# A change to a kernel

A Trainium2 kernel in Tile. Each change is traced through the code before it is run; then its result is given, and at the end why.

## The inputs

From the reference program:

~~~python
D_MODEL = 1024
BATCH = 1
SEQ = 1024
DEPTH = 1
HEAD_DIM = 64
HEADS_PER_GROUP = 4
DILATED_GROUPS = ((128, 1), (512, 4), (2048, 16))
N_GROUPS = len(DILATED_GROUPS)
N_ATTN_HEADS = N_GROUPS * HEADS_PER_GROUP
ATTN_WIDTH = N_ATTN_HEADS * HEAD_DIM
ATTN_OUT_WIDTH = HEADS_PER_GROUP * HEAD_DIM
ROT_DIM = HEAD_DIM // 4
ROPE_THETA = 500000.0
BLOCK = 128
POOL_WINDOWS = (2, 4, 8, 16)
POOL_GROUP_WIDTH = 128
POOL_WIDTH = len(POOL_WINDOWS) * POOL_GROUP_WIDTH
N_BRANCHES = 2
IN_WIDTH = 3 * ATTN_WIDTH + POOL_WIDTH + N_BRANCHES * D_MODEL
D_FF = 2816
RMS_EPS = 1e-6
kernel_name = "hybrid_dilated_attn_pool_macaron_block"
_drawn_inputs = setup_inputs
def setup_inputs(seed: int = 0) -> dict:
    key = jax.random.key(seed)
    ks = jax.random.split(key, 20)
    f32 = jnp.float32
    def nrm(k, shape, fan_in):
        return jax.random.normal(k, shape, f32) * (fan_in ** -0.5)
    def gain(k, shape):
        return 1.0 + 0.02 * jax.random.normal(k, shape, f32)
    L = DEPTH
    return {
        "x": jax.random.normal(ks[0], (BATCH, SEQ, D_MODEL), f32),
        "ffn1_norm": gain(ks[1], (L, D_MODEL)),
        "ffn1_w1": nrm(ks[2], (L, D_MODEL, D_FF), D_MODEL),
        "ffn1_w3": nrm(ks[3], (L, D_MODEL, D_FF), D_MODEL),
        "ffn1_w2": nrm(ks[4], (L, D_FF, D_MODEL), D_FF),
        "mix_norm": gain(ks[5], (L, D_MODEL)),
        "w_in": nrm(ks[6], (L, D_MODEL, IN_WIDTH), D_MODEL),
        "w_branch_attn": nrm(ks[7], (L, ATTN_OUT_WIDTH, D_MODEL), ATTN_OUT_WIDTH),
        "w_branch_pool": nrm(ks[8], (L, POOL_WIDTH, D_MODEL), POOL_WIDTH),
        "pool_w": nrm(ks[9], (L, len(POOL_WINDOWS), POOL_GROUP_WIDTH, POOL_GROUP_WIDTH), POOL_GROUP_WIDTH),
        "pool_scale": gain(ks[10], (L, POOL_WIDTH)),
        "w_out": nrm(ks[11], (L, D_MODEL, D_MODEL), D_MODEL),
        "ffn2_norm": gain(ks[12], (L, D_MODEL)),
        "ffn2_w1": nrm(ks[13], (L, D_MODEL, D_FF), D_MODEL),
        "ffn2_w3": nrm(ks[14], (L, D_MODEL, D_FF), D_MODEL),
        "ffn2_w2": nrm(ks[15], (L, D_FF, D_MODEL), D_FF),
        "final_norm": gain(ks[16], (D_MODEL,)),
    }
def setup_inputs(seed=0):
    import zlib
    import numpy as np
    out = dict(_drawn_inputs(seed))
    spreads = {}
    factors = {'ffn1_norm': 6.117,
     'mix_norm': 5.766,
     'pool_scale': 17.093,
     'ffn2_norm': 24.269,
     'final_norm': 8.19}
    for name, (base, spread) in spreads.items():
        noise = np.random.default_rng([zlib.crc32(name.encode()), seed]).standard_normal(out[name].shape)
        drawn = base * np.exp(spread * noise) if base else spread * noise
        out[name] = __import__('jax').numpy.asarray(drawn.astype(out[name].dtype))
    for name, factor in factors.items():
        out[name] = (out[name] * factor).astype(out[name].dtype)
    return out
~~~

## The kernel

This version passes the check below. Parts that the changes do not touch are left out, as marked.

~~~python
import math
from contextlib import ExitStack
import numpy as np
import concourse.bass as bass
import concourse.tile as tile
from concourse import mybir
from concourse._compat import with_exitstack
F32 = mybir.dt.float32
F32R = mybir.dt.float32r
AF = mybir.ActivationFunctionType
OP = mybir.AluOpType
AX = mybir.AxisListType
P = 128
S = 1024
D = 1024
NT = S // P
KT = D // P
DFF = 2816
NFT = DFF // P
EPS = 1e-6
HALF = 512
# ... lines 22 to 36 left out
class Stream:
    def __init__(self, nc, pool):
        self.nc, self.pool = nc, pool
        self.pieces, self.tiles = [], {}
        self.depth = self.n_loaded = self.n_used = self.n_back = self.end = 0
# ... lines 42 to 46 left out
    def load(self):
        while self.n_loaded < self.end and self.room():
# ... lines 49 to 72 left out
NPAIR = NFT // 2
PAIRS = [slice(j, min(j + 2, NPAIR)) for j in range(0, NPAIR, 2)]
# ... lines 75 to 87 left out
MIX = []
# ... lines 89 to 93 left out
AHEAD = 4
# ... lines 95 to 127 left out
):
    nc = tc.nc
    ve, ac, gp, pe = nc.vector, nc.scalar, nc.gpsimd, nc.tensor
# ... lines 131 to 133 left out
    keep = ctx.enter_context(sbuf("keep", "right"))
# ... lines 135 to 140 left out
        return keep.tile([P, 1024], F32, tag="tmp", bufs=TMP_BUFS, name=name)
    def row(name):
        return keep.tile([P, 1024], F32, tag="raw", bufs=RAW_BUFS, name=name)
    def h_tile(name):
        return keep.tile([P, D], F32, tag="h", bufs=NT, name=name)
# ... lines 146 to 158 left out
    def load_gain(src, name):
        t = keep.tile([P, D], F32, tag="gain", bufs=1, name=f"gain_{name}")
# ... lines 161 to 164 left out
    def ffn_pieces(w1, w3, w2, ahead):
        order = [(j, w, i) for j in range(NPAIR) for w in (w1, w3) for i in range(2)]
        order.sort(key=lambda o: (o[2], o[0]) if o[0] < ahead else (2,))
        spare = lambda j, i: (h_tile,) if ahead == 3 and (j, i) == (0, 1) else ()
        raws.pieces += [(w[2 * j + i], (1024,), *spare(j, i)) for j, w, i in order]
        by = w2.rearrange("(j o p) c -> o p j c", o=2, p=P)
# ... lines 171 to 207 left out
    raws.end = len(raws.pieces)
# ... lines 209 to 212 left out
        ac.activation(out, h[t], AF.Square, accum_out=inv[t][:, 0:1])
    def inverse(t):
        st = inv[t]
        ve.tensor_scalar(st[:, 0:1], st[:, 0:1], 1.0 / D, EPS, op0=OP.mult, op1=OP.add)
        gp.tensor_tensor(st[:, 1:2], st[:, 0:1], mhalf, op=OP.pow)
    def scaled(t, out, gain):
        ve.scalar_tensor_tensor(out, h[t], inv.pop(t)[:, 1:2], gain, op0=OP.mult, op1=OP.mult)
    def norm_rows(t, gain, name, alloc=row):
# ... lines 221 to 223 left out
        scaled(t, y, gain)
        return y
    SUMS = ("t4", "b22", "b11", "t2", "b21", "t3", "t1")
    LOWS, HIGHS = slice(0, HALF), slice(HALF, S)
    def sums_of_x(pool, name, order, **kw):
        return {
            s: tuple(pool.tile([P, 4, HALF], F32R, name=f"x{part}_{s}_{name}", **kw) for part in ("hi", "lo"))
            for s in order
        }
    class Sevens:
        def __init__(self, name, X, fw, fs=None):
# ... lines 235 to 237 left out
            self.norm = None
            self.led = {}
        def half_tile(self, tag, n):
            return self.fs.tile([P, HALF], F32, tag=tag, bufs=4, name=f"{tag}_{self.name}{n}")
        def split(self, src, n, eng=None):
            w = self.fw.tile([P, 2, HALF], F32R, tag="wc", bufs=4, name=f"wc_{self.name}{n}")
            ac.activation(w[:, 0], src, AF.Copy)
# ... lines 245 to 248 left out
        def product(self, p, w, x, start=True):
            hi, lo = self.X[x]
            order = [(k, q) for q in self.terms for k in range(4)]
            for n, (k, q) in enumerate(order):
# ... lines 253 to 255 left out
    ORDER = (1, 6, 2, 7, 5, 4, 3)
    class Quad:
        def __init__(self, sv, n):
            self.sv, self.n = sv, n
# ... lines 260 to 265 left out
        def operand(self, m, eng=None):
            if m in self.w:
                return
            self.summed(m)
            self.w[m] = self.sv.split(self.src.pop(m), f"{self.n}{m}", eng)
        def summed(self, m, whole=True, eng=ve):
# ... lines 272 to 277 left out
            n, half_tile = self.n, self.sv.half_tile
# ... lines 279 to 284 left out
            elif m == 6:
                if self.s1 is None:
                    self.s1 = half_tile("s", f"{n}1")
                    ve.tensor_tensor(self.s1, a21, a22, op=OP.add)
                if not whole:
# ... lines 290 to 302 left out
        def run(self, m, back=True):
            if m not in self.w:
                self.operand(m)
            w, n = self.w.pop(m), self.n
            x = {1: "b11", 2: "b21", 3: "b22", 4: "t4", 5: "t1", 6: "t2", 7: "t3"}[m]
            key = {1: "x", 2: "x", 5: "v", 3: "v"}.get(m, m)
            first = key not in self.bank
            if first:
                self.bank[key] = bank("mm" if key in ("x", "v") else "acc", f"u_{self.sv.name}{n}{m}")
            self.sv.product(self.bank[key], w, x, start=first)
# ... lines 313 to 315 left out
    class Rows:
        def __init__(self, X, what, src, t, tag="acc", p=None, eng=ac):
            q = t % 4
            self.hi, self.lo = (v[:, :, q * P:(q + 1) * P] for v in X[what])
            p = self.flat = bank(tag, f"x_{what}_{t}") if p is None else p
# ... lines 321 to 323 left out
            if eng is ac:
                ac.activation(self.hi, self.p, AF.Copy)
# ... lines 326 to 329 left out
        def keep(self, dst):
            ac.activation(dst.rearrange("p (k q) -> p k q", k=4), self.p, AF.Copy)
    class Parts:
# ... lines 333 to 338 left out
        def higher(self):
            ac.activation(self.hi, self.src, AF.Copy)
        def lower(self, eng=ve):
            eng.tensor_tensor(self.lo, self.src, self.hi.bitcast(F32), op=OP.subtract)
    class Entry:
        def __init__(self, sv, todo, low, more):
            self.sv, self.todo, self.low, self.more = sv, todo, low, more
            self.banks = {}
        def operand(self, i):
            if i < len(self.todo):
                self.todo[i][0].operand(self.todo[i][1], gp)
        def out(self, i):
            self.todo[i][2](self.todo[i][1], self.banks.pop(i))
        def product(self, i):
            self.banks[i] = self.todo[i][0].run(self.todo[i][1])
        def run(self, high, after, first=0):
            X = self.sv.X
            def scaled_rows(t):
                return high(t, 1)
            def first_less(p12, t):
                t1 = h[t][:, LOWS]
                ve.tensor_tensor(t1, p12, self.low[t - 4][:, LOWS], op=OP.subtract)
                return t1
            def second(s, t1, t2):
                ve.tensor_tensor(t2, s.flat, t1, op=OP.subtract)
            def third(t2, p, t):
                ve.tensor_tensor(p, t2, self.low[t - 4][:, LOWS], op=OP.subtract)
            def fourth(t2, t):
                t4 = t2 if t == 7 else self.sv.half_tile("s", f"t4_{t}") if t == 5 else h[t][:, HIGHS]
                ve.tensor_tensor(t4, t2, self.low[t - 4][:, HIGHS], op=OP.subtract)
# ... lines 369 to 375 left out
            def turned_rows(y, t, tag="acc"):
                return Rows(X, "b22", y[:, HIGHS], t, tag)
            y = scaled_rows(4)
            self.operand(first + 2)
            r4 = {}
            def take_fourth(t2, t):
                r4[t] = Parts(X, "t4", fourth(t2, t), t, False)
            for t in range(4, NT - 1):
# ... lines 384 to 386 left out
                high(t + 1, 0)
# ... lines 388 to 391 left out
                t2 = bank("acc", f"x_t2_{t}")
                s.lower()
                second(s, t1, t2)
# ... lines 395 to 399 left out
                r2 = Parts(X, "t2", t2, t)
                r1 = Parts(X, "t1", t1, t)
                third(t2, p12, t)
                r1.lower(gp)
                self.operand(k + 2)
# ... lines 405 to 408 left out
                r3 = Parts(X, "t3", p12, t)
                r3.lower()
                if t < 6:
                    take_fourth(t2, t)
                after(t)
                self.operand(i + 4)
# ... lines 415 to 422 left out
            before, t2 = t2, bank("acc", f"x_t2_{t}")
            second(s, t1, t2)
            r2 = Parts(X, "t2", t2, t)
            self.more(0)
            third(t2, p12, t)
            r2.lower()
            r3 = Parts(X, "t3", p12, t)
# ... lines 430 to 437 left out
            take_fourth(t2, t)
# ... lines 439 to 444 left out
    class Pair:
        def __init__(self, sv, j, sums, early=False, u2=None):
            self.sv, self.j, self.sums = sv, j, sums
            self.place_of = [tmp, h_tile if early else tmp]
            self.u2 = u2 or (lambda n: sv.half_tile("u", n))
            self.y = []
            self.A, self.B = Quad(sv, f"{j}a"), Quad(sv, f"{j}b")
            self.u = {}
            self.led = sv.led.get(j)
            self.order = ORDER if self.led is None else (2, *(m for m in ORDER if m not in (1, 2)))
            self.late = []
        def fetch_a(self):
            if self.led is not None:
                nc.sync.dma_start(self.place(0, slice(HALF, S)), self.led[0])
        def fetch_b(self):
            if self.led is not None:
                self.u[2] = self.u2(f"{self.j}2")
                nc.sync.dma_start(self.u[2], self.led[1])
        def place(self, row, cols):
            while len(self.y) <= row:
                self.y.append(self.place_of[len(self.y)](f"y_{self.sv.name}{self.j}_{len(self.y)}"))
            return self.y[row][:, cols]
        def a(self, m):
            self.a_out(m, self.A.run(m))
        def b(self, m):
            self.b_out(m, self.B.run(m))
        def a_out(self, m, p):
# ... lines 472 to 474 left out
            if m == 1:
                ac.activation(u2, p, AF.Copy)
            elif m == 6:
                ve.tensor_tensor(u2, p, u2, op=OP.add)
            elif m == 2:
                c = self.place(0, lows)
                if self.led is not None:
                    ve.tensor_tensor(c, p, u2, op=OP.add)
                    self.lit(c, lows)
                elif self.sv.norm is not None:
                    ve.tensor_tensor(c, p, self.sv.norm[:, lows], op=OP.mult)
# ... lines 486 to 494 left out
            elif m == 4:
                u3 = self.place(1, lows)
                ve.scalar_tensor_tensor(u3, p, -1.0, u3, op0=OP.mult, op1=OP.add)
# ... lines 498 to 502 left out
        def functions(self, cs=None):
            if cs is None:
# ... lines 505 to 507 left out
        def lit(self, c, cols):
            if self.sv.norm is not None:
                gp.tensor_tensor(c, c, self.sv.norm[:, cols], op=OP.mult)
# ... lines 511 to 513 left out
        def b_out(self, m, p):
# ... lines 515 to 517 left out
            if m == 1:
                u[2] = self.u2(f"{j}2")
                ac.activation(u[2], p, AF.Copy)
            elif m == 6:
                ve.tensor_tensor(u[2], p, u[2], op=OP.add)
            elif m == 2:
                c = self.place(0, lows)
                if self.led is not None:
                    u[3] = self.sv.half_tile("u", f"{j}3")
                    ve.tensor_tensor(u[3], p, u[2], op=OP.add)
                    p = u[3]
                ve.tensor_tensor(c, p, c, op=OP.mult)
            elif m == 7:
                if 3 not in u:
                    u[3] = self.sv.half_tile("u", f"{j}3")
                ve.tensor_tensor(u[3], p, u[2], op=OP.add)
            elif m == 5:
                c = self.sv.half_tile("u", f"{j}4")
                ve.tensor_tensor(c, p, u[3], op=OP.add)
                d = self.place(1, highs)
                ve.tensor_tensor(d, d, c, op=OP.mult)
            elif m == 4:
                ve.scalar_tensor_tensor(u[3], p, -1.0, u[3], op0=OP.mult, op1=OP.add)
                d = self.place(1, lows)
                ve.tensor_tensor(d, d, u[3], op=OP.mult)
            else:
                ve.tensor_tensor(u[2], p, u[2], op=OP.add)
                d = self.place(0, highs)
                ve.tensor_tensor(d, d, u[2], op=OP.mult)
            self.functions(late)
        def finish(self, place=None):
            for _ in self.parts(place):
                pass
        def parts(self, place=None, apart=False):
            j, y = self.j, self.y
            lows, highs = slice(0, HALF), slice(HALF, S)
            a11, a21, a12, a22 = (y[0][:, lows], y[0][:, highs], y[1][:, lows], y[1][:, highs])
            def spill(m, src):
                nc.sync.dma_start(self.sums[m][j // 2][:, j % 2, :], src)
            both = (place or row)(f"gb_{self.sv.name}{j}")
            spill(2, a11)
            spill(3, a22)
            ve.tensor_tensor(both, y[0], y[1], op=OP.add)
            spill(4, both[:, lows])
            spill(1, both[:, highs])
            yield
            e = both[:, lows] if place else self.sv.half_tile("u", f"{j}5")
            sums = ((6, a12, a12, a22, OP.subtract), (5, a21, a21, a11, OP.subtract), (0, e, a11, a22, OP.add))
            for m, to, a, b, how in sums:
                if m == 0 and place:
                    yield
                ve.tensor_tensor(to, a, b, op=how)
                spill(m, to)
# ... lines 571 to 616 stand in the diff
                end = Pair(sv, NPAIR - 1, sums)
                for m in ORDER[:2]:
                    end.A.operand(m)
# ... lines 620 to 625 stand in the diff
            n = len(items)
            res = []
            for k, (w, m, out) in enumerate(items):
                if k + 2 < n:
                    items[k + 2][0].operand(items[k + 2][1])
                if k == 7:
                    d.load(0, tmp)
                    d.load(1, row)
                if k == n - 4:
                    d.sums_w(0)
                if k == n - 2:
                    raws.back(2)
                    d.sums_w(1)
                res.append(w.run(m, k < n - 1))
                if k == n - 1:
                    d.dp = room()
                    d.load(2)
                    d.begin(0)
                if k > 0:
                    items[k - 1][2](items[k - 1][1], res[k - 1])
            d.begin(1)
            end.b_out(ORDER[-1], res[-1])
        return d
    def spilled(name):
        return [
            [dram.tile([P, js.stop - js.start, HALF], F32, name=f"gs_{name}{m}_{js.start}") for js in PAIRS]
            for m in range(7)
        ]
    class Down:
        def __init__(self, name, sums, half_tile, pair):
            self.name, self.sums, self.half_tile = name, sums, half_tile
            self.parts = pair.parts(self.place)
            self.steps = [(m, s) for m in range(len(DOWN)) for s in range(len(PAIRS))]
            self.held, self.g, self.ops, self.banks = {}, {}, {}, {}
            self.n_lo = 0
            self.last_shared = len(self.steps) - (2 if name == "f1" else len(PAIRS))
            self.right, self.apart = {}, set()
# ... lines 663 to 672 left out
        def load(self, i, alloc=None):
# ... lines 674 to 676 left out
            nc.sync.dma_start(g, self.sums[DOWN[m].left][s])
            self.g[i] = g
        def split(self, side, srcs, n):
# ... lines 680 to 686 left out
            for src in srcs:
                n = src.shape[1]
                c = slice(at, at + n)
                ac.activation(hi[:, c], src, AF.Copy)
                for q in range(n if eng is gp else 1):
                    o = slice(q, q + 1) if eng is gp else slice(0, n)
# ... lines 693 to 724 left out
        def multiply(self, i, t):
# ... lines 726 to 730 left out
            for j in range(size):
                first, last = s == 0 and j == 0, s == len(PAIRS) - 1 and j == size - 1
                for q, (l, r) in enumerate(three(tuple(v[:, j, ts] for v in a), tuple(v[:, j, :] for v in w))):
                    pe.matmul(self.banks[m][t], l, r, start=(first and q == 0), stop=(last and q == 2))
        def add(self, m, t):
            for (th, n), sign in DOWN[m].to:
                hs = h[4 * th + t][:, n * HALF:(n + 1) * HALF]
                by = 0.5 * sign
                if self.halves is not None:
                    by = self.halves[sign][:, 4 * th + t:4 * th + t + 1]
                ve.scalar_tensor_tensor(hs, self.banks[m][t], by, hs, op0=OP.mult, op1=OP.add)
        def run(self, pool, after, tick=None):
# ... lines 743 to 747 left out
            for i, (m, s) in enumerate(self.steps):
# ... lines 749 to 757 left out
                ahead = tick is None and m == len(DOWN) - 1 and i + 2 < n
# ... lines 759 to 766 left out
                if m == len(DOWN) - 1 and tick is None:
                    raws.depth = max(3, len(PAIRS) + 1 - s)
                if i == 1:
                    next(self.parts, None)
# ... lines 771 to 777 left out
                if i in (0, 2):
                    next(self.parts, None)
                if tick is not None:
# ... lines 781 to 794 left out
    norm = keep.tile([P, S], F32, tag="gain", bufs=1, name="norm_ffn1")
    LED = (4, 5)
    led_dram = [dram.tile([P, HALF], F32, name=f"led{q}") for q in range(4)]
# ... lines 798 to 801 left out
    def xt(th, k):
        return turned_x[th, k // 2].rearrange("p (k c) -> p k c", k=2)[:, k % 2]
# ... lines 804 to 809 left out
    def load_all():
# ... lines 811 to 817 left out
        def led_weight(q):
            led_in.append(sv1.half_tile("s", f"led{q}"))
# ... lines 820 to 835 left out
        features(1, 1)
        load_rows(0, 1)
        weight(0, HIGHS)
        load_rows(2, 3)
        for j in (1, 2, 3):
            weight(j, HIGHS)
        more(6)
        load_rows(4, 5, 6, 7)
    def pre_run(sv, todo, first, low):
        return Entry(sv, [(*((q.A, m, q.a_out), (q.B, m, q.b_out))[k],) for q, m in todo for k in range(2)], low,
                     lambda n, part=0: first.A.summed(6, part > 1, gp) if part else first.A.operand((6, 7, 5, 4)[n], gp))
    def begin_up1():
        load_all()
        sv1.norm = norm
        idle = bank("mm", "idle")
        for _ in range(13):
            pe.matmul(idle[:, :P], ones, ones, start=True, stop=True)
        ve.memset(fours, -0.5)
        ve.tensor_scalar(less, gain1, -1.0, None, op0=OP.mult)
        pairs = [Pair(sv1, j, sums, True, (lambda n: u2_last[:, :HALF]) if j == 2 else None) for j in range(3)]
        quads = [q for p in pairs for q in (p.A, p.B)]
        outs = [f for p in pairs for f in (p.a_out, p.b_out)]
        def gain(k):
            return gain1[:, k:k + 1]
        def part(what, k, n):
            return X[what][n][:, k % 4]
        def high(what, k, src, by=None, eng=ac):
            if eng is ac:
                ac.activation(part(what, k, 0), src, AF.Copy, **({} if by is None else {"scale": by}))
            else:
                ve.tensor_scalar(part(what, k, 0), src, by, None, op0=OP.mult)
        def low(what, k, src, by=None, eng=ve):
            hi, lo = part(what, k, 0).bitcast(F32), part(what, k, 1)
            if by is None:
                eng.tensor_tensor(lo, src, hi, op=OP.subtract)
            else:
                ve.scalar_tensor_tensor(lo, src, by, hi, op0=OP.mult, op1=OP.subtract)
# ... lines 873 to 885 stand in the diff
            ve.scalar_tensor_tensor(xt(0, k + 4), xt(0, k + 4), less[:, k + 4:k + 5], t2[k],
                                    op0=OP.mult, op1=OP.add)
        def led_high(q):
            led_w[q] = fp.tile([P, 2, HALF], F32R, tag="wc", bufs=4, name=f"wc_led{q}")
            ac.activation(led_w[q][:, 0], led_in[q], AF.Copy)
            gp.tensor_tensor(led_w[q][:, 1], led_in[q], led_w[q][:, 0].bitcast(F32), op=OP.subtract)
        def led_run(q):
            led_p[q] = bank("acc", f"u_led{q}")
            sv1.product(led_p[q], led_w.pop(q), "b11")
        def led_out(q):
            ac.activation(led_in[q], led_p.pop(q), AF.Copy)
            nc.sync.dma_start(led_dram[q], led_in[q])
            sv1.led.setdefault(LED[q // 2], [None, None])[q % 2] = led_dram[q]
        led_w, led_p = {}, {}
        def squares_of_x(t):
            ac.activation(rows_of_x[t], rows_of_x[t], AF.Square, accum_out=means[:, t:t + 1])
        def inverses(b):
            c = slice(4 * b, 4 * b + 4)
            ve.tensor_scalar(means[:, c], means[:, c], 1.0 / D, EPS, op0=OP.mult, op1=OP.add)
            gp.tensor_tensor(roots[:, c], means[:, c], fours, op=OP.pow)
        def spread(b, p=None):
            p = p or bank("acc", f"norm{b}")
            for k in range(4):
                t = 4 * b + k
                pe.transpose(p[:, k * P:(k + 1) * P], roots[:, t:t + 1].to_broadcast([P, P]), ident)
            return p
        def spread_copy(b, p):
            ac.activation(norm[:, (LOWS, HIGHS)[b]], p, AF.Copy)
        def half_roots(b):
            for sign in (1, -1):
                c = slice(4 * b, 4 * b + 4)
                ve.tensor_scalar(halves[sign][:, c], roots[:, c], 0.5 * sign, None, op0=OP.mult)
        def operand(n, m):
            quads[n].operand(m, gp)
        banks = {}
        def run(n, m):
            banks[n] = quads[n].run(m)
        def out(n, m):
            outs[n](m, banks[n])
            pairs[n // 2].functions()
        first = {}
        def split_high(n, c):
            if n not in first:
                quads[n].get()
                first[n] = fp.tile([P, 2, HALF], F32R, tag="wc", bufs=4, name=f"wc_first{n}")
            ac.activation(first[n][:, 0, c], quads[n].a[0][:, c], AF.Copy)
        def split_low(n, c):
            w = first[n]
            gp.tensor_tensor(w[:, 1, c], quads[n].a[0][:, c], w[:, 0, c].bitcast(F32), op=OP.subtract)
        def run_first(n, ks, terms):
            if n not in banks:
                banks[n] = quads[n].bank["x"] = bank("mm", f"u_first{n}")
            w, (hi, lo) = first[n], X["b11"]
            for i in terms:
                for k in ks:
                    r = slice(k * P, (k + 1) * P)
                    a, b = three((w[:, 0, r], w[:, 1, r]), (hi[:, k, :], lo[:, k, :]))[i]
                    pe.matmul(banks[n], a, b, start=(k == 0 and i == 0), stop=(k == 3 and i == terms[-1]))
        FRONT, BACK = slice(0, 2 * P), slice(2 * P, HALF)
        high("b11", 0, xt(0, 0), gain(0))
        high("b11", 1, xt(0, 1), gain(1), ve)
        split_high(0, FRONT)
        split_high(0, BACK)
        split_low(0, FRONT)
        low("b11", 0, xt(0, 0), gain(0))
        low("b11", 1, xt(0, 1), gain(1))
        split_low(0, BACK)
        split_high(1, FRONT)
        split_low(1, FRONT)
        split_high(1, BACK)
# ... lines 956 to 1077 stand in the diff
    X_mix = {}
    def down_room(name):
        return dstack.enter_context(sbuf(f"down_{name}"))
    def room1():
        scope.close()
        X_mix.update(sums_of_x(xstack.enter_context(sbuf("xa")), "mix", ("b21", "b11")))
        return down_room("f1")
    def load_residual():
        for t in range(NT):
            h[t] = h_tile(f"h{t}")
            nc.scalar.dma_start(h[t], x[t * P:(t + 1) * P, :])
    def load_small():
        nc.scalar.dma_start(cnt, c_cnt.to_broadcast([P, 4, 16]))
        nc.scalar.dma_start(psc, pool_scale)
    gains_of = []
    with sbuf("up1", "right") as fp:
        sv1 = Sevens("f1", X, fp)
        with tc.manual_schedule():
            begun = begin_up1()
        down = up(sv1, sums, load_residual, "f1", room1, begun)
        gains_of.append(load_gain(mix_norm, "mix"))
        down.halves = halves
    raws.depth = RAW_BUFS
    qk_dram = [dram.tile([2, 2, HD, S], F32, name=f"qk{u}") for u in range(HPAIRS * GROUPS)]
    table_dram = dram.tile([2 * GROUPS, P, P], F32, name="table")
    v_dram = [dram.tile([P, 2, S], F32, name=f"v{u}") for u in range(HPAIRS * GROUPS)]
    pool_dram = [dram.tile([P, 2, S], F32, name=f"pool{g}") for g in range(4)]
    gate_dram = [dram.tile([P, 2, S], F32, name=f"gate{d}") for d in range(KT)]
    def by_tiles(g, v, half):
        if g == 1:
            return v.rearrange("p (r b j) -> p b r j", r=4, b=2)[:, half]
        if g == 2:
            return v.rearrange("p (c n) -> p c n", c=8)[:, :, half * HD:(half + 1) * HD]
        return v[:, half * HALF:(half + 1) * HALF]
    def from_bank(g, p):
        if g == 1:
            return p.rearrange("p (j r) -> p r j", r=4)
        if g == 2:
            return p.rearrange("p (n c) -> p c n", c=8)
        return p
    class Mix:
        def __init__(self, sv, q):
            self.kind, self.g, self.hp = MIX[q]
            self.q = q
            self.quad = Quad(sv, f"m{q}")
            self.order = self.g if self.kind in ("qk", "v") else 0
            self.y, self.then = [], None
        def place(self, row_, half):
# ... lines 1126 to 1129 left out
            return by_tiles(self.order, self.y[row_], half)
        def out(self, m, p):
            p = from_bank(self.order, p)
            gate = self.kind == "gate"
            if m == 1:
                ac.activation(self.place(0, 1), p, AF.Copy)
            elif m == 6:
                u2 = self.place(0, 1)
                ve.tensor_tensor(u2, p, u2, op=OP.add)
            elif m == 2:
                ac.activation(self.place(0, 0), p, AF.Sigmoid if gate else AF.Copy)
            elif m == 7:
                ve.tensor_tensor(self.place(1, 0), p, self.place(0, 1), op=OP.add)
            else:
                if m == 5:
                    c = self.place(1, 1)
                    ve.tensor_tensor(c, p, self.place(1, 0), op=OP.add)
                elif m == 4:
                    c = self.place(1, 0)
                    ve.scalar_tensor_tensor(c, p, -1.0, c, op0=OP.mult, op1=OP.add)
                else:
                    c = self.place(0, 1)
                    ve.tensor_tensor(c, p, c, op=OP.add)
                if gate:
                    self.then = c
        def activate(self):
            if self.then is not None:
                ac.activation(self.then, self.then, AF.Sigmoid)
                self.then = None
        def finish(self):
            return {"qk": self.rotate, "v": self.turn, "pool": self.window, "gate": self.store}[self.kind]()
# ... lines 1161 to 1167 left out
        def rotate(self):
# ... lines 1169 to 1181 left out
            for n in (1, 0):
                part = ro[:, n, :].rearrange("p (j c) -> p j c", j=4)
                ve.tensor_tensor(part, part, tab[:, :, n], op=OP.mult)
# ... lines 1185 to 1191 left out
        def turn(self):
            yield 1
            for hp in range(HPAIRS):
                u = hp * GROUPS + self.g
                parts = [keep.tile([P, S], F32R, tag="h", bufs=NT, name=f"v{u}_{part}") for part in range(2)]
                for b in range(2):
# ... lines 1198 to 1201 left out
                    hi, lo = (v[:, b * HALF:(b + 1) * HALF] for v in parts)
                    ac.activation(hi, p, AF.Copy)
# ... lines 1204 to 1206 left out
                for part, v in enumerate(parts):
                    nc.sync.dma_start(v_dram[u][:, part], v.bitcast(F32))
        def window(self):
            yield 1
            for a in range(2):
# ... lines 1212 to 1224 left out
                ve.tensor_tensor(st[:, :w], src[:, :w], cnt[:, g, :w], op=OP.mult)
                yield 1
                ve.scalar_tensor_tensor(src[:, w:], src[:, w:], 1.0 / w, y[:, w:], op0=OP.mult, op1=OP.subtract)
# ... lines 1228 to 1230 left out
                for c in (LOWS, HIGHS):
                    ac.activation(hi[:, c], src[:, c], AF.Copy)
# ... lines 1233 to 1236 left out
                for c in (LOWS, HIGHS):
# ... lines 1238 to 1241 left out
                    ac.activation(hi[:, c], p, AF.Identity, scale=psc[:, g:g + 1])
                    ve.scalar_tensor_tensor(lo[:, c], p, psc[:, g:g + 1], hi[:, c].bitcast(F32),
                                            op0=OP.mult, op1=OP.subtract)
# ... lines 1245 to 1253 left out
    def load_table(g):
        tables[g] = keep.tile([P, 4, 2, P], F32, tag="gain", bufs=1, name=f"table{g}_in")
# ... lines 1256 to 1259 left out
    def split_late(i):
# ... lines 1261 to 1265 left out
        if op is None:
            hi = keep.tile([P, 1024], F32R, tag="tmp", bufs=TMP_BUFS, name=f"late_hi{i}")[:, :n]
# ... lines 1268 to 1273 left out
        for c in range(0, n, HALF):
            c = slice(c, min(c + HALF, n))
            ac.activation(hi[:, c], w[:, c], AF.Copy)
# ... lines 1277 to 1289 left out
    def split_ring(u, n):
        hi, lo, y = ring[u][n // 2]
        c = (LOWS, HIGHS)[n % 2]
        ac.activation(hi[:, c], y[:, c], AF.Copy)
# ... lines 1294 to 1301 left out
        return keep.tile([P, S], F32R, tag="h", bufs=NT, name=name)
    def row_part(name):
        return keep.tile([P, S], F32R, tag="raw", bufs=RAW_BUFS, name=name)
# ... lines 1305 to 1325 left out
    items = [(q, m) for q in range(len(MIX)) for m in ORDER if q >= AHEAD or m not in (1, 2)]
    def mix_operand(k, part=0):
        if k < len(items):
            q, m = items[k]
# ... lines 1330 to 1333 left out
            else:
                mixes[q].quad.operand(m, None if k > 3 else gp)
    entry = Entry(svm, [(q.quad, m, q.out) for j in (0, 2) for m in (1, 2) for q in mixes[j:j + 2]], h[:4],
                  mix_operand)
    with sbuf("steps1", "right") as pool:
# ... lines 1339 to 1349 left out
        def make_tables(tag):
            tab = own_row("table")[:, :768]
            for c, n in ((0, 4), (4, 2)):
# ... lines 1353 to 1355 left out
                ac.activation(tab[:, c * P:(c + n) * P], p[:, :n * P], AF.Copy)
            nc.sync.dma_start(table_dram.rearrange("b m p -> m b p"), tab.rearrange("p (b c) -> p b c", c=P))
        def rows_first(t, tag):
            rs = [Rows(X_mix, "b11", h[t][:, LOWS], t, tag), Rows(X_mix, "b21", h[t][:, HIGHS], t, tag)]
# ... lines 1360 to 1376 left out
        tasks = {
# ... lines 1378 to 1387 left out
            39: [(entry.operand, 0), (entry.operand, 1)],
# ... lines 1389 to 1396 left out
    X_mix.update(sums_of_x(xstack.enter_context(sbuf("xt")), "mix", ("t2",)))
    X_mix.update(sums_of_x(mstack.enter_context(sbuf("xb")), "mix", ("b22", "t3", "t1", "t4")))
# ... lines 1399 to 1409 left out
    with tc.manual_schedule():
# ... lines 1411 to 1413 left out
        for k in range(len(items) + 4):
            if k - 1 in results and items[k - 1][1] in (1, 5):
                mixes[items[k - 1][0]].out(items[k - 1][1], results.pop(k - 1))
            mix_operand(k + 2)
            if k + 3 < len(items) and items[k + 3][1] in (7, 4):
                mix_operand(k + 3, 2)
            if k - 2 in range(len(items)):
                mixes[items[k - 2][0]].activate()
            if k < len(items):
                q, m = items[k]
# ... lines 1424 to 1426 left out
            if k - 1 in results:
                q, m = items[k - 1]
                mixes[q].out(m, results.pop(k - 1))
                if m == 3:
                    later.append([k, mixes[q].finish(), mixes[q].kind])
            for job in list(later):
                if job[0] <= k and not (job[-1] == "pool" and k < len(items) and items[k][1] == 5):
                    wait = next(job[1], 0)
# ... lines 1435 to 1439 left out
            if k == 7 * 12:
                tables.clear()
                mask = keep.tile([P, 384], F32, tag="gain", bufs=1, name="mask")
                nc.sync.dma_start(mask, c_mask)
            if k == len(items) - 12:
                later.append([k, first_ring()])
            if k == len(items) - 6:
                load_branch(0)
                load_pool(2, "b11", 0)
                load_pool(3, "b11", 1)
            if k == len(items) - 5:
                load_pool(0, "t2", 0)
                load_pool(1, "t2", 1)
            if k == len(items) - 4:
# ... lines 1454 to 1478 left out
    def first_w_o():
        x, y, how = DOWN[0].right
        for st in range(2):
# ... lines 1482 to 1488 left out
            for q in range(2):
                ac.activation(w[:, 0, q], a[:, q], AF.Copy)
# ... lines 1491 to 1495 left out
    def split_whole(i, eng):
        w, src = w_o_tile(i), w_o_in.pop(i)
        ac.activation(w[:, 0], src, AF.Copy)
        for q in range(2 if eng is gp else 1):
            c = slice(q, q + 1) if eng is gp else slice(0, 2)
# ... lines 1501 to 1503 left out
    slots = [(hp, g, i) for hp in range(HPAIRS) for g in ((0, 1, 2), (1, 2, 0))[hp] for i in range(NT)]
# ... lines 1505 to 1508 left out
    quarters = [X_mix["b21"][part].rearrange("p k c -> p (k c)")[:, n * S:(n + 1) * S]
                for n in range(2) for part in range(2)]
    def ring_place(n):
# ... lines 1512 to 1514 left out
        def place(dt, name):
            t = places.pop(0)
            return t if dt is F32R else t.bitcast(F32)
# ... lines 1518 to 1526 left out
        by = d.rearrange("(b p r) c -> b p r c", b=2, r=4)
# ... lines 1528 to 1535 left out
    def make_factors(hp, eng):
# ... lines 1537 to 1548 left out
        eng.tensor_tensor(f, w, l, op=OP.mult)
# ... lines 1550 to 1552 left out
        eng.tensor_tensor(f, w, top.to_broadcast(every), op=OP.mult)
        f_of[hp] = sums_o.tile([P, GROUPS, NT * 2, HD], F32, tag="f", bufs=1, name=f"f_of{hp}")
        for g in range(GROUPS):
# ... lines 1556 to 1560 left out
            else:
                ac.activation(f_of[hp][:, g], src, AF.Copy)
# ... lines 1563 to 1570 left out
    def blocks(g, i):
        return 1 if tokens(g, i)[2] is None else 2
# ... lines 1573 to 1605 left out
    def exponents(s):
# ... lines 1607 to 1609 left out
        for a in range(2):
            ac.activation(e[:, a, :], e[:, a, :], AF.Exp, bias=st[:, a:a + 1], scale=-1.0,
# ... lines 1612 to 1619 left out
        tiles, n = pair(q)
# ... lines 1621 to 1630 left out
    def split_p(q):
        tiles, n = pair(q)
# ... lines 1633 to 1635 left out
        for p, c0, w in todo:
            ac.activation(hi[:, c0:c0 + w], p, AF.Copy)
# ... lines 1638 to 1643 left out
    def values(q, tag="acc"):
        both = outs[q] = bank(tag, f"o{q}")
        for s in (2 * q, 2 * q + 1):
# ... lines 1647 to 1651 left out
            j, end = 0, 3 * n - 1
            for b in range(n):
                c = slice((i + 1 - n + b) * P, (i + 2 - n + b) * P)
                for l, r in three(tuple(v[:, c] for v in v_of[hp * GROUPS + g]), tuple(w[:, :, b, :] for w in pt)):
                    pe.matmul(p, l, r, start=(j == 0), stop=(j == end))
# ... lines 1657 to 1677 left out
    def combine(hp, half, adds, lower):
        c = (LOWS, HIGHS)[half]
        o = [own[hp, g][:, c] for g in range(GROUPS)]
        for g in range(GROUPS):
            ve.tensor_tensor(o[g], o[g], factor_rows(hp, g, half), op=OP.mult)
# ... lines 1683 to 1688 left out
        ac.activation(hi, o[2], AF.Copy)
# ... lines 1690 to 1710 left out
    def end_branches():
        while ends:
# ... lines 1713 to 1716 left out
            ve.tensor_tensor(gb[:, cols], p, gb[:, cols], op=OP.mult)
# ... lines 1718 to 1747 left out
    def merge(k):
# ... lines 1749 to 1760 left out
        ve.tensor_tensor(t[:, 0], t[:, 0], p, op=OP.mult)
# ... lines 1762 to 1766 left out
    def advance(gen, n=1):
        for _ in range(n):
            next(gen, None)
# ... lines 1770 to 1784 left out
    with tc.manual_schedule():
# ... lines 1786 to 1793 left out
        for q in range(N // 2):
# ... lines 1795 to 1800 left out
            if q == 0 or q % 2 == 1:
                next(fill, None)
            if q > 0:
                trans_p(q - 1)
                splits[q - 1] = split_p(q - 1)
                next(fill, None)
                if q % 4 == 1:
                    next(fill, None)
# ... lines 1809 to 1841 left out
        next(fill, None)
# ... lines 1843 to 1847 left out
        next(fill, None)
# ... lines 1849 to 1854 left out
        for n in range(8):
            advance(combines[1][n // 4])
            if n not in (3, 5, 7):
                next(fill, None)
# ... lines 1859 to 1864 left out
    assert next(fill, None) is None
# ... lines 1866 to 1879 left out
    sums = spilled("f2")
# ... lines 1881 to 1883 left out
    pairs = [Pair(sv2, j, sums, True) for j in range(2)]
    entry2 = pre_run(sv2, [(q, m) for q in pairs for m in (1, 2)], pairs[0], h)
# ... lines 1886 to 1906 left out
    def hi_o(i):
        ops[i] = o_parts(i)
        ac.activation(ops[i][0], lefts[i], AF.Copy)
    def lo_o(i):
        hi, lo = ops[i]
        ve.tensor_tensor(lo, lefts.pop(i), hi.bitcast(F32), op=OP.subtract)
    def split_o(i):
        if i == 0:
            ops[i] = o_parts(i)
            (hi, lo), src = ops[i], lefts.pop(i)
            for q in range(2):
                ac.activation(hi[:, q], src[:, q], AF.Copy)
# ... lines 1919 to 1930 left out
    def add_o(m, t):
        for (th, n), sign in DOWN[m].to:
# ... lines 1933 to 1935 left out
            else:
                ve.scalar_tensor_tensor(hs, banks[m][t], -1.0, hs, op0=OP.mult, op1=OP.add)
# ... lines 1938 to 1945 left out
    def rows_first2(t):
        return [Rows(X2, "b11", h[t][:, LOWS], t), Rows(X2, "b21", h[t][:, HIGHS], t)]
# ... lines 1948 to 1954 left out
    with tc.manual_schedule():
# ... lines 1956 to 1982 left out
        X2.update(sums_of_x(late["xa"], "f2", ("b21", "b11")))
# ... lines 1984 to 2014 left out
        raws.end = len(raws.pieces)
# ... lines 2016 to 2031 left out
        entry2.operand(0)
        entry2.operand(1)
# ... lines 2034 to 2048 left out
        X2.update(sums_of_x(x2.enter_context(sbuf("x2b")), "f2", ("t2", "t3", "t1", "t4", "b22")))
# ... lines 2050 to 2071 left out
    down = up(sv2, sums, load_residual2, "f2", room2, pairs)
# ... lines 2073 to 2078 left out
    def low_half(t):
        y, st = h_tile(f"n4_{t}"), small.tile([P, 4], F32, tag="nlast", name=f"nst_last{t}")
        ac.activation(y[:, LOWS], h[t][:, LOWS], AF.Square, scale=D ** -0.5, accum_out=st[:, 0:1])
# ... lines 2082 to 2085 left out
    def with_gain(t):
        y = ends[t][0]
        ve.tensor_tensor(y[:, LOWS], h[t][:, LOWS], final_gain[:, LOWS], op=OP.mult)
    def high_half(t):
        y, st = ends[t]
        ac.activation(y[:, HIGHS], h[t][:, HIGHS], AF.Square, scale=D ** -0.5, accum_out=st[:, 2:3])
# ... lines 2092 to 2095 left out
    def send_out(t):
        y, st = ends[t]
        rows = slice(t * P, (t + 1) * P)
        ve.scalar_tensor_tensor(y[:, HIGHS], h[t][:, HIGHS], st[:, 3:4], final_gain[:, HIGHS],
                                op0=OP.mult, op1=OP.mult)
        nc.sync.dma_start(out[rows, HIGHS], y[:, HIGHS])
        if t > 4:
            ac.activation(y[:, LOWS], y[:, LOWS], AF.Copy, scale=st[:, 3:4])
            nc.scalar.dma_start(out[rows, LOWS], y[:, LOWS])
    def send_low(t):
        y, st = ends[t]
        rows = slice(t * P, (t + 1) * P)
        ve.scalar_tensor_tensor(y[:, LOWS], h[t][:, LOWS], st[:, 3:4], final_gain[:, LOWS],
                                op0=OP.mult, op1=OP.mult)
# ... lines 2110 to 2157 left out
def _layout(i):
    a = {k: np.asarray(v) for k, v in i.items()}
# ... lines 2160 to 2207 left out
~~~

## The check

Each version is built for the chip and then run in the instruction-level simulator with its race detector on. The run must end, and the outputs must be finite and agree with the reference within bounds. A version can fail by a data race, a semaphore race, a deadlock, NaN or inf, wrong values, a read of memory that it has not written, or a refusal by the build. The simulator fills memory that was never written with NaN and refuses most reads of bytes that still belong to an earlier tile. Tile gives a tile its slot at its first write; tiles of one tag take their slots in the order in which the code first writes them, while other ready work may be reordered; a deadlock over slots is found when the kernel is built.

## Change 1, to the kernel above

~~~diff
--- before.py
+++ after.py
@@ -571,46 +571,55 @@
                 if apart:
                     yield
     def up(sv, sums, between, name, room, begun):
+        last = ORDER[-1]
+        whole = NPAIR - 1 if sv.norm is not None else len(begun)
+        pairs = begun + [Pair(sv, j, sums) for j in range(len(begun), whole)]
+        then = Pair(sv, whole, sums)
+        parts, res = [], []
         with tc.manual_schedule():
-            last = ORDER[-1]
-            items = [(q, w, m, out) for q in begun for w, out in ((q.A, q.a_out), (q.B, q.b_out))
-                     for m in ORDER if m not in (1, 2)]
-            then = Pair(sv, len(begun), sums)
+            items = [(q, w, m, out) for q in pairs for w, out in ((q.A, q.a_out), (q.B, q.b_out))
+                     for m in q.order if q not in begun or m not in (1, 2)]
             ahead = [(w, m) for _, w, m, _ in items] + [(then.A, m) for m in ORDER[:2]]
-            parts, res = [], []
             for k, (q, w, m, out) in enumerate(items):
                 p, _, before, out = items[k - 1]
+                n = pairs.index(q)
+                if q not in begun and w is q.A and m == q.order[3]:
+                    q.fetch_b()
                 if before == 5:
                     out(before, res[k - 1])
                 ahead[k + 2][0].operand(ahead[k + 2][1])
                 res.append(w.run(m))
-                if m == last:
+                if w is q.A and m == last:
+                    if n + 1 < whole:
+                        pairs[n + 1].fetch_a()
+                    if n == NPAIR - 2:
+                        between()
+                if m == last and q in begun:
                     raws.depth = 6 if q is not begun[-1] else 4
                 if k > 0:
                     if before != 5:
                         out(before, res[k - 1])
                     for g in parts:
                         next(g, None)
+                        if q not in begun:
+                            next(g, None)
                     if p is not q:
                         parts.append(p.parts(apart=True))
+                        if q not in begun:
+                            next(parts[-1])
+                            next(parts[-1])
             out = items[-1][3]
             out(last, res[-1])
             for g in parts:
                 for _ in g:
                     pass
-            begun[-1].finish()
-        for j in range(len(begun), NPAIR - 1):
+            pairs[-1].finish()
+        for j in range(whole, NPAIR - 1):
             q, then = then or Pair(sv, j, sums), None
-            for m in q.order[:3]:
-                q.a(m)
-            q.fetch_b()
-            for m in q.order[3:]:
+            for m in q.order:
                 q.a(m)
             if j == NPAIR - 2:
                 between()
-            if j + 1 in sv.led:
-                then = Pair(sv, j + 1, sums)
-                then.fetch_a()
             for m in q.order[:-2]:
                 q.b(m)
             if j == NPAIR - 2:
@@ -620,6 +629,7 @@
             for m in q.order[-2:]:
                 q.b(m)
             q.finish()
+        end = then or end
         d = Down(name, sums, sv.half_tile, end)
         with tc.manual_schedule():
             items = [(w, m, out) for w, out in ((end.A, end.a_out), (end.B, end.b_out)) for m in ORDER]
@@ -873,13 +883,11 @@
         def first_sum(k):
             ve.tensor_tensor(xt(1, k), xt(1, k), xt(0, k), op=OP.subtract)
         def scaled_b22(k):
-            ve.tensor_scalar(xt(1, k + 4), xt(1, k + 4), gain(k + 4), None, op0=OP.mult)
-            high("b22", k, xt(1, k + 4))
+            ac.activation(xt(1, k + 4), xt(1, k + 4), AF.Copy, scale=gain(k + 4))
         t2 = {}
         def second_sum(k):
             t2[k] = bank("acc", f"x_t2_{k}")
             ve.scalar_tensor_tensor(t2[k], xt(1, k), less[:, k:k + 1], xt(1, k + 4), op0=OP.mult, op1=OP.add)
-            high("t2", k, t2[k])
         def third_sum(k):
             ve.scalar_tensor_tensor(xt(0, k), xt(0, k), less[:, k:k + 1], t2[k], op0=OP.mult, op1=OP.add)
         def fourth_sum(k):
@@ -956,122 +964,138 @@
         split_low(1, BACK)
         run_first(0, (0, 1), (0, 1, 2))
         run_first(1, (0, 1), (0, 1, 2))
-        high("b11", 2, xt(0, 2), gain(2))
-        high("b11", 3, xt(0, 3), gain(3), ve)
-        low("b11", 2, xt(0, 2), gain(2))
-        low("b11", 3, xt(0, 3), gain(3))
+        def high_b21(k):
+            high("b21", k, xt(0, k), gain(k))
+        def low_b21(k):
+            low("b21", k, xt(0, k), gain(k))
+        def high_b22(k):
+            high("b22", k, xt(1, k + 4))
+        def low_b22(k):
+            low("b22", k, xt(1, k + 4))
+        def sums_of(k):
+            second_sum(k)
+            third_sum(k)
+            fourth_sum(k)
+        for k in (2, 3):
+            high("b11", k, xt(0, k), gain(k))
+        for k in (2, 3):
+            low("b11", k, xt(0, k), gain(k))
         run_first(0, (2, 3), (0, 2, 1))
         run_first(1, (2, 3), (0, 2, 1))
         operand(2, 1)
         operand(3, 1)
+        high_b21(4)
+        low_b21(4)
         out(0, 1)
+        high_b21(5)
         led_high(0)
-        for k in (4, 5):
-            high("b21", k, xt(0, k), gain(k), ve if k == 5 else ac)
-            low("b21", k, xt(0, k), gain(k))
+        low_b21(5)
         run(2, 1)
         out(1, 1)
+        high_b21(6)
         led_high(1)
-        for k in (6, 7):
-            high("b21", k, xt(0, k), gain(k), ve if k == 7 else ac)
-            low("b21", k, xt(0, k), gain(k))
+        high_b21(7)
+        low_b21(6)
+        low_b21(7)
         run(3, 1)
+        for k in (0, 1):
+            scaled_b22(k)
         out(2, 1)
         led_high(2)
         for k in (0, 1):
-            scaled_b22(k)
+            high_b22(k)
             first_sum(k)
         led_run(0)
         out(3, 1)
         led_high(3)
-        for k in (0, 1):
-            low("b22", k, xt(1, k + 4))
         for k in (2, 3):
             scaled_b22(k)
+            high_b22(k)
             first_sum(k)
         led_run(1)
+        operand(0, 2)
         led_out(0)
-        operand(0, 2)
-        for k in (2, 3):
-            low("b22", k, xt(1, k + 4))
         squares_of_x(0)
         squares_of_x(1)
         led_run(2)
         led_out(1)
         operand(1, 2)
+        led_run(3)
+        sums_of(0)
+        low_b22(0)
+        high("t2", 0, t2[0])
         squares_of_x(2)
+        sums_of(1)
+        low_b22(1)
+        high("t2", 1, t2[1])
+        for k in (0, 1):
+            low("t2", k, t2[k])
         squares_of_x(3)
-        led_run(3)
-        for k in (0, 1):
-            second_sum(k)
-            low("t2", k, t2[k])
-            third_sum(k)
-            fourth_sum(k)
         inverses(0)
         led_out(2)
         operand(2, 2)
         run(0, 2)
         led_out(3)
         operand(3, 2)
+        operand(4, 1)
         norm_p = bank("acc", "norm0")
-        second_sum(2)
-        low("t2", 2, t2[2])
-        third_sum(2)
-        fourth_sum(2)
+        sums_of(2)
+        high("t2", 2, t2[2])
         half_roots(0)
+        sums_of(3)
+        high("t2", 3, t2[3])
+        for k in (2, 3):
+            low("t2", k, t2[k])
         run(1, 2)
         p = spread(0, norm_p)
         spread_copy(0, p)
-        second_sum(3)
-        low("t2", 3, t2[3])
-        third_sum(3)
-        fourth_sum(3)
         out(0, 2)
-        operand(4, 1)
+        for k in (2, 3):
+            low_b22(k)
+        operand(5, 1)
         squares_of_x(4)
         squares_of_x(5)
         run(2, 2)
         out(1, 2)
-        operand(5, 1)
         squares_of_x(6)
         squares_of_x(7)
+        out(2, 2)
         rstack.close()
         X.update(sums_of_x(scope.enter_context(sbuf("x1b")), "f1", SUMS[5:]))
-        out(2, 2)
         more(8)
+        operand(4, 2)
         run(3, 2)
-        operand(4, 2)
         inverses(1)
+        for k in (0, 1):
+            high("t3", k, xt(0, k))
+            low("t3", k, xt(0, k))
         out(3, 2)
-        for k in (0, 1):
-            high("t3", k, xt(0, k), None, ac)
-            low("t3", k, xt(0, k))
+        operand(5, 2)
         run(4, 1)
         out(4, 1)
-        operand(5, 2)
         for k in (2, 3):
             high("t3", k, xt(0, k))
             low("t3", k, xt(0, k))
+        operand(0, 6)
         run(5, 1)
         out(5, 1)
-        operand(0, 6)
-        half_roots(1)
         for k in (0, 1):
             high("t1", k, xt(1, k), gain(k))
             low("t1", k, xt(1, k), gain(k))
+        half_roots(1)
         run(4, 2)
         p = spread(1)
         operand(0, 7)
+        spread_copy(1, p)
         out(4, 2)
-        spread_copy(1, p)
         for k in (2, 3):
             high("t1", k, xt(1, k), gain(k))
             low("t1", k, xt(1, k), gain(k))
         run(5, 2)
-        out(5, 2)
         for k in range(4):
             high("t4", k, xt(0, k + 4))
             low("t4", k, xt(0, k + 4))
+        out(5, 2)
         return pairs
     sums = spilled("f1")
     xstack, mstack, dstack = ExitStack(), ExitStack(), ExitStack()
~~~

### Trace

1. The hunks, in order.
   - `up`: `pairs`, `whole`, `then`. For ffn1 one manual schedule now covers pairs 0 to 9, including led fetches, `between()` and stepped `parts` (tags tmp, h, raw, u, s, wc; banks mm, acc).
   - Tail loop: starts at `whole`, with the led fetches dropped.
   - `end = then or end`.
   - `scaled_b22`: a ScalarE Copy with a scale, in place. The `high` calls leave `scaled_b22` and `second_sum`.
   - `begin_up1`: b21, b22, t2, t3, t1, t4, operands, outs and `half_roots` are reordered (wc, acc, mm).

2. Which pairs exist? NPAIR = 22 // 2 = 11. In ffn1 `sv1.norm = norm` is set and `begun` has 3, so `whole` = 10, `pairs` is 0..9 and `then` is Pair 10. `range(10, 10)` is empty, so `end` is never bound, but `then or end` returns `then` first; the printed parts of `Pair` define no truth method. `ahead` ends with `then.A` for 1 and 6, which replaces the two operands the old loop prepared. `ahead[k + 2]` at the last k = n-1 is index n+1, inside n+2 entries. If norm is None for ffn2, as the constructor sets it, `whole` = 2; the loop takes `then` once, sets it to None, and binds `end` at j = 9. The names close.

3. Do led pairs get their halves? The new Pairs are built after `begin_up1` filled `sv1.led`, so 4 and 5 have order (2, 6, 7, 5, 4, 3). Pair 3's A, m = 3, calls `pairs[4].fetch_a()`, which writes y0 highs from `led_dram[0]`. `a_out(2)` of pair 4 reads it much later. `fetch_b` comes before the operand and run of `q.order[3]` = 5 in A, and `b_out(2)` reads `u[2]` after A ends. For unled pairs both fetches do nothing. Every source is written first.

4. Can tmp slots lock under a fixed order? At the end of pair 3's A, y0_3, y1_3 and y0_4 are live: three. Entering pair 4, `next(parts[-1])` runs twice, doing both, spills and sum 6; the next item steps sums 5 and 0. y1_4 first appears at m = 7, after pair 3's parts have all been issued. An unled pair writes y0 while the previous two rows are live: also three. TMP_BUFS is left out, but `begin_up1` holds y0 of pairs 0, 1 and 2 together in tmp, all created by m = 1 and not spilled until after `up` begins. At least three exist, so this closes.

5. Tag u has four buffers. Per pair the order is u2, u3, j4, j5. e_3 is written at pair 4's first item and last read one item later; `fetch_b` for u2_4 comes at the fourth. Its predecessors are pair 3's, all read by instructions already issued. Raw: `both` takes a row while `raws.depth` is 4, whereas the begun stage already had `both` beside depth 6. Room logic is left out, but the visible demand is smaller.

6. PSUM across quads: x is allocated at m = 1 and read out last at m = 2; v goes from 5 to 3. B's m = 1 runs before A's out(3), so v_A and x_B are live: two mm banks. `out(1)` precedes `run(2)`, since 6 sits between. `out(5)` is emitted before `run(4)`, and 3 adds to v only afterwards. For led pairs m = 2 is the first x product with start true. Four x banks live together in `begin_up1` (quads 0 to 3), so mm is sufficient.

7. `between()` now runs inside the manual schedule at n = 9, after A's last product. Its ScalarE-queue DMAs wait for h slots, whose earlier users (among them the second rows of pairs 0 to 2) have all issued their reads by pair 3. No wait points forward. `pairs[-1].finish()` spills pair 9 before `Down` is built.

8. Arithmetic in `begin_up1`: is anything overwritten early? `third_sum(k)` overwrites xt(0, k) for k 0..3; b11 high and low and `first_sum` for all four precede it. `fourth_sum(k)` overwrites xt(0, k+4); all b21 highs and lows for 4..7 precede `run(3, 1)`. `low_b22` now follows the sums but reads xt(1, k+4), which the sums only read. t1 reads xt(1, k), unchanged after `first_sum`. t3 and t4 read the results of the third and fourth sums. b22 lows finish before the first m = 3. Each value is the intended one.

9. `scaled_b22` uses Copy with a [128, 1] scale, the form `high` already uses. The Trainium skill page "ScalarE: Activation LUTs" gives scale as an immediate or per-partition operand, so the result is x times gain. The element-for-element in-place form matches `squares_of_x`. It is legal.

10. wc has four buffers. Live before each product: first0 and first1; then w2, w3, led0. After `led_run(3)`: w02, w12. After `operand(2, 2)`: three. `run(0, 2)` drops one, then (3, 2) and (4, 1) make four: w12, w22, w32, w41. `run(1, 2)` precedes `operand(5, 1)`, `run(2, 2)` precedes (4, 2), `run(3, 2)` precedes (5, 2), `run(4, 1)` precedes (0, 6). The count never exceeds four. (4, 2) and (5, 2) still follow `more(8)`.

11. Acc banks are the tighter question. When `sums_of(1)` writes t2_1, led2 and led3 await `led_out`, and t2_0 awaits `low("t2", 0)`, later on VectorE. That is four. Before, t2_0 was finished before t2_1, so three sufficed. If acc had only three, VectorE would wait on its own later instruction. Eight banks exist and mm needs at least four; `bank` is left out, so acc's count is not printed. An even split gives exactly four. Afterwards norm0, t2_2 and t2_3 make three, and norm1 comes alone. No line shows fewer than four.

12. Norm: `inverses(0)` follows squares 0..3, `spread_copy(0)` precedes `out(0, 2)`, and rows close after squares 4..7. `inverses(1)` precedes `half_roots(1)` and `spread(1)`. The high half is copied before the first `items` output touches it. ScalarE `high` and VectorE sums on one t2 bank are serialized by the dependency tracking over the tile.

13. Weighing: data values close in steps 3, 8 and 12; slots close in steps 4, 5 and 10. The riskiest new access is the write of t2_1 with led2, led3 and t2_0 live, which fits if acc has four banks; a slot deadlock is the only remaining alternative. The forecast is that the check is met.

Verdict before the run: it passes the check (chance of passing: 82 in 100).

### Result

The version passed the check. It also gave the right result on a Trainium2 chip.

## Why change 1 passed

A near version deadlocked:

~~~text
DeadlockException: Deadlock detected!
Tile gain_mix_3599 (needed by I-3600, InstDMACopy from kernel.py::161) is waiting for a slot of tag 'gain' of pool 'keep' (bufs=1); all of that tag's slots are held by norm_ffn1_143.
Tile y_f14_1_1678 (needed by I-1679, InstTensorTensor from kernel.py::490) is waiting for a slot of tag 'tmp' of pool 'keep' (bufs=3); all of that tag's slots are held by y_f13_0_1341, y_f13_1_1405, y_f14_0_1451.
If the tiles on a line above must be live at the same time, raise bufs= for their tag or give some of them another tag.
  line 2223, in kernel: with tile.TileContext(nc) as tc:
~~~

From that version to this one:

~~~diff
--- before.py
+++ after.py
@@ -602,6 +602,11 @@
                     for g in parts:
                         next(g, None)
+                        if q not in begun:
+                            next(g, None)
                     if p is not q:
                         parts.append(p.parts(apart=True))
+                        if q not in begun:
+                            next(parts[-1])
+                            next(parts[-1])
             out = items[-1][3]
             out(last, res[-1])
~~~

The risk is the `tmp` tag in the joined schedule, which the message gives as `bufs=3`. Pair 3 keeps two rows there until its last sum has read them. `pairs[n + 1].fetch_a()` writes y0 of pair 4 at the end of pair 3's A, so all three slots are taken.

Pair 3's `parts` need four steps: `both` with its spills, then sums 6, 5 and 0. This version takes two steps when it appends the generator at pair 4's first item, and two more at the second through the extra `next(g, None)`. Pair 4's order is 2, 6, 7, 5, 4, 3, so the output of m = 7 comes at the fourth item. By then both old rows have been read.

The near version lacks those added calls. It steps once at the second item and once at the third. The output of 7 then writes `y_f14_1` before the next step, while sums 5 and 0 still have to read `y_f13_0` and `y_f13_1`. The message names exactly those two and `y_f14_0` as holders. The `gain_mix` line follows: `norm_ffn1` is not released while the schedule is stuck.

The deciding rule comes from the message and the code: under the manual schedule, where both are on the same engine, the last read of an old row must be issued before the write that needs its slot.

The trace in hindsight. The forecast was right. Step 4 decided it: three rows live, parts stepped twice on entry and twice at the next item, y1_4 only at m = 7.

Step 5 is false where it says "e_3 is written at pair 4's first item and last read one item later". Sum 0 is the fourth step, so e_3 is both written and spilled at the second item. Step 3 is false where it puts `fetch_b` before the operand of 5: `ahead[k + 2]` prepares that operand two items earlier, and only the run of 5 follows `fetch_b`. Its conclusion stands, since `b_out(2)` reads `u[2]` only in B.

Step 4's lower bound of three for `TMP_BUFS` leaned on the left-out part of `a_out`; the message gives exactly 3. Step 11 left the acc bank count to a guess of an even split; the pass settles that the four live banks it counted fit. Step 5 left the raw room logic open, and the pass settles that too.

To carry over. When per-pair loops are merged into one manual schedule with stepped generators, count for each tag the item at which the generator issues its last read of an old tile against the item that first writes the tile needing that slot.
